# A change to a kernel

A Trainium2 kernel in Tile for eight cores. Each change is traced through the code before it is run; then its result is given, and at the end why.

## The inputs

From the reference program:

~~~python
D_MODEL = 1024
BATCH = 1
SEQ = 256
DEPTH = 2
MEM_LEN = 256
EPS = 1e-6
SB_HEADS = 8
SB_HEAD_DIM = 64
SB_WIDTH = SB_HEADS * SB_HEAD_DIM
SB_BLOCK = 128
GLA_HEADS = 4
GLA_DK = 64
GLA_DV = 128
GLA_KW = GLA_HEADS * GLA_DK
GLA_VW = GLA_HEADS * GLA_DV
GLA_GATE_RANK = 16
GLA_GATE_TAU = 16.0
GLA_CHUNK = 64
CA_HEADS = 4
CA_HEAD_DIM = 128
CA_WIDTH = CA_HEADS * CA_HEAD_DIM
N_BRANCH = 3
IN_SPLITS = (SB_WIDTH, SB_WIDTH, SB_WIDTH, GLA_KW, GLA_KW, GLA_VW, GLA_GATE_RANK, GLA_VW, CA_WIDTH, N_BRANCH * D_MODEL)
IN_WIDTH = 3 * SB_WIDTH + 2 * GLA_KW + 2 * GLA_VW + GLA_GATE_RANK + CA_WIDTH + N_BRANCH * D_MODEL
D_FF = 2816
N_EXPERTS = 8
TOP_K = 2
D_FF_EXPERT = 3584
N_DENSE = (DEPTH + 1) // 2
N_MOE = DEPTH // 2
kernel_name = 'hybrid_sb_gla_memxattn_moe_trunk'
_drawn_inputs = setup_float32
def setup_float32(seed: int = 0) -> dict:
    key = jax.random.key(0)
    ks = jax.random.split(key, 24)
    f32 = jnp.float32
    L = DEPTH
    def nrm(k, shape, fan_in):
        return jax.random.normal(k, shape, f32) * (fan_in ** -0.5)
    def gain(k, shape):
        return 1.0 + 0.1 * jax.random.normal(k, shape, f32)
    return {
        'x': jax.random.normal(ks[0], (BATCH, SEQ, D_MODEL), f32),
        'mem': jax.random.normal(ks[1], (BATCH, MEM_LEN, D_MODEL), f32),
        'mix_norm_g': gain(ks[2], (L, D_MODEL)),
        'w_in': nrm(ks[3], (L, D_MODEL, IN_WIDTH), D_MODEL),
        'sb_q_g': gain(ks[4], (L, SB_HEAD_DIM)),
        'sb_k_g': gain(ks[5], (L, SB_HEAD_DIM)),
        'gla_a_up': nrm(ks[6], (L, GLA_GATE_RANK, GLA_KW), GLA_GATE_RANK),
        'gla_a_b': 0.1 * jax.random.normal(ks[7], (L, GLA_KW), f32),
        'gla_o_g': gain(ks[8], (L, GLA_DV)),
        'ca_q_g': gain(ks[9], (L, CA_HEAD_DIM)),
        'ca_k_g': gain(ks[10], (L, CA_HEAD_DIM)),
        'mem_norm_g': gain(ks[11], (L, D_MODEL)),
        'w_mem_kv': nrm(ks[12], (L, D_MODEL, 2 * CA_WIDTH), D_MODEL),
        'w_br_sb': nrm(ks[13], (L, SB_WIDTH, D_MODEL), SB_WIDTH),
        'w_br_gla': nrm(ks[14], (L, GLA_VW, D_MODEL), GLA_VW),
        'w_br_ca': nrm(ks[15], (L, CA_WIDTH, D_MODEL), CA_WIDTH),
        'w_out': nrm(ks[16], (L, D_MODEL, D_MODEL), D_MODEL),
        'ffn_norm_g': gain(ks[17], (L, D_MODEL)),
        'ff_w_gate_up': nrm(ks[18], (N_DENSE, D_MODEL, 2 * D_FF), D_MODEL),
        'ff_w_down': nrm(ks[19], (N_DENSE, D_FF, D_MODEL), D_FF),
        'moe_w_router': nrm(ks[20], (N_MOE, D_MODEL, N_EXPERTS), D_MODEL),
        'moe_w_gate_up': nrm(ks[21], (N_MOE, N_EXPERTS, D_MODEL, 2 * D_FF_EXPERT), D_MODEL),
        'moe_w_down': nrm(ks[22], (N_MOE, N_EXPERTS, D_FF_EXPERT, D_MODEL), D_FF_EXPERT),
    }
def setup_float32(seed=0):
    import zlib
    import numpy as np
    out = dict(_drawn_inputs(seed))
    spreads = {}
    factors = {'ca_q_g': 2.844}
    for name, (base, spread) in spreads.items():
        noise = np.random.default_rng([zlib.crc32(name.encode()), seed]).standard_normal(out[name].shape)
        drawn = base * np.exp(spread * noise) if base else spread * noise
        out[name] = __import__('jax').numpy.asarray(drawn.astype(out[name].dtype))
    for name, factor in factors.items():
        out[name] = (out[name] * factor).astype(out[name].dtype)
    return out
def setup_inputs():
    return {k: jnp.asarray(v).astype(jnp.bfloat16) for k, v in setup_float32(0).items()}
~~~

## The kernel

This version passes the check below. Parts that the changes do not touch are left out, as marked.

~~~python
import ml_dtypes
import numpy as np
import concourse.bass as bass
import concourse.tile as tile
from concourse import mybir
F32 = mybir.dt.float32
BF = mybir.dt.bfloat16
ACT = mybir.ActivationFunctionType
OP = mybir.AluOpType
AX = mybir.AxisListType
ALL8 = ("core_a", "core_b", "hbm")
GROUPS = [list(range(8))]
# ... lines 13 to 25 left out
def _const_bf():
# ... lines 27 to 29 left out
    parts = [
        ("ident", (s == t) * 1.0),
# ... lines 32 to 34 left out
        ("lt", (s < t) * 1.0),
        ("glam", ((s // 64 == t // 64) & (s <= t)) * 1.0),
# ... lines 37 to 40 left out
    for name, p in parts:
        CB[name] = o
        o += p.shape[1]
    return np.concatenate([p for _, p in parts], axis=1).astype(ml_dtypes.bfloat16)
# ... lines 45 to 53 stand in the diff
    def keep(i):
        return tc.keep_in_program_order(i) if pinned[0] else i
    class Pinned:
        def __init__(self, eng):
# ... lines 58 to 61 left out
    V = Pinned(nc.vector)
    M = Pinned(nc.tensor)
    def table(name):
        t = nc.scalar.preload_act_table_set(name)
        for i in tab[1]:
            tc.add_manual_dep(t.ins, i.ins.name, order, reason="function table order")
        tab[0], tab[1] = t, []
    def act(*a, **k):
        i = nc.scalar.activation(*a, **k)
        tc.add_manual_dep(i.ins, tab[0].ins.name, order, reason="function table order")
        tab[1].append(i)
        return keep(i)
    table("natural_log_exp_and_others")
    ctx = nc.allow_non_contiguous_dma(reason="small parameter and column-slice loads")
# ... lines 76 to 80 left out
    P = sb.__enter__()
# ... lines 82 to 96 left out
    psm = tc.psum_pool(name="ps", bufs=1)
    PS = psm.__enter__()
    turn = [0]
    def ps(shape, dtype=F32, tag=None):
        if tag is None:
            tag = ["pg", "pq", "pr", "pd"][turn[0] % 4]
            turn[0] += 1
        return PS.tile(shape, dtype, tag=tag, name=tag, bufs=1)
    def ps512(n=512, tag=None):
        return ps([128, n], tag=tag)
    def sync_after(i, anchor):
        tc.add_manual_dep(i.ins, anchor.ins.name, mybir.DependencyInfo(mybir.DependencyClass.Sync, mybir.DependencyReason.DATA),
                          reason="placed behind its anchor")
# ... lines 110 to 122 stand in the diff
    scant = P.tile([128, 4, 64], F32, name="scant")
    nc.gpsimd.memset(scant[:], 1.0)
    nc.gpsimd.memset(scant[:, :, 0:1], 0.0)
# ... lines 126 to 129 left out
    for a in range(2):
        nc.scalar.dma_start(out=xt[:, a, :], in_=ins["x"][0, a * 128:a * 128 + 128, :])
    nc.scalar.dma_start(out=cb[:, 0:128], in_=cbd[:, 0:128])
    def C(name, rows=128, base=0):
        if name in CM:
            return cm[base:base + rows, CM[name][0] * 128:CM[name][0] * 128 + 128]
        return cb[base:base + rows, CB[name]:CB[name] + 128]
    scanm = scant[:].rearrange("p a b -> p (a b)")
    iota = cb[:, CB["iota"]:CB["iota"] + CAP]
# ... lines 139 to 165 stand in the diff
    def dma(eng, out, in_, after=None):
        d = eng.dma_start(out=out, in_=in_)
        for a in after or ():
            tc.add_manual_dep(d.ins, a.ins.name, mybir.DependencyInfo(mybir.DependencyClass.Sync, mybir.DependencyReason.DATA),
                              reason="keeps bulk loads off the DMA queues until an exchange is out")
        return d
    def multi(l, c0, c1, n, off, w):
        return w_in[l, :, c0:c1].rearrange("(k p) (s c) -> p k s c", p=128, s=n)[:, :, :, bass.ds(off, w)]
# ... lines 174 to 177 left out
    def load_win(l, ws, after=None):
        win = slot(ws, [128, 8, WM], BF, f"win{l}")
        dma(nc.sync, win[:, :, 640:656], kpc(w_in[l, :, 2560:2576]), after)
        dma(nc.sync, win[:, :, 576:640], kpc(w_in[l, :, bass.ds(2576 + pid * 64, 64)]), after)
        for s in range(2):
            dma(nc.sync, win[:, :, s * 64:s * 64 + 64], kpc(w_in[l, :, bass.ds(s * 512 + pid * 64, 64)]), after)
        if l == 0:
            nc.sync.dma_start(out=memt[:], in_=ins["mem"][0].rearrange("(a p) d -> p a d", p=128))
            nc.sync.dma_start(out=cb[:, 128:CW], in_=cbd[:, 128:CW])
        dma(nc.sync, win[:, :, 448:576], kpc(w_in[l, :, bass.ds(3088 + h4 * 128, 128)]), after)
        if l == 0:
            B0.load_mem()
        for s in range(2):
            dma(nc.sync, win[:, :, 320 + s * 64:384 + s * 64], kpc(w_in[l, :, bass.ds(1536 + s * 256 + h4 * 64, 64)]), after)
        dma(nc.sync, win[:, :, 128:192], kpc(w_in[l, :, bass.ds(1024 + pid * 64, 64)]), after)
# ... lines 193 to 195 left out
    class Blob:
# ... lines 197 to 203 left out
        def load_mem(self, after=None):
            dma(nc.sync, self.wmem[:, :, 0:128], kpc(ins["w_mem_kv"][self.l, :, bass.ds(h4 * 128, 128)]), after)
            dma(nc.sync, self.wmem[:, :, 128:192], kpc(ins["w_mem_kv"][self.l, :, bass.ds(512 + pid * 64, 64)]), after)
        def load_gates(self, after=None):
            for b in range(3):
                dma(nc.sync, self.wg[:, b], kpc(w_in[self.l, :, bass.ds(3600 + b * 1024 + pid * 128, 128)]), after)
        def load_out(self, after=None):
# ... lines 211 to 225 left out
    def piece_gu(u, part, kh):
# ... lines 227 to 229 left out
        return guw[u][:, kh * 4:kh * 4 + 4, part, :], kpc(ins["moe_w_gate_up"][0, 0, kh * 512:kh * 512 + 512, part * 3584 + j * 128:part * 3584 + (j + n) * 128])
    def piece_dn(k, a, b):
        if k not in dnw:
            dnw[k] = slot(8 + k, [128, 7, 1024], BF, f"dn{k}")
        return dnw[k][:, a:b, :], ins["moe_w_down"][0, 0, (k * 7 + a) * 128:(k * 7 + b) * 128, :].rearrange("(j p) d -> p j d", p=128)
# ... lines 235 to 241 left out
    def moe_load(us, after=None):
        while pieces and us > 0.3:
            f, args, t = pieces.pop(0)
            us -= t
            o, i = f(*args)
            dma(nc.sync, o, i, after)
    B0 = Blob(0, 1)
    B1 = Blob(1, 9)
    win0 = load_win(0, 0)
    xo = slot(4, [32, 1024], BF, "xo", 12288)
    nc.sync.dma_start(out=xo[:], in_=ins["x"][0, bass.ds(pid * 32, 32), :])
    B0.load_gates()
# ... lines 254 to 272 stand in the diff
        act(o, o, ACT.Exp, scale=-0.5)
    def rowss(src, nm):
        ss = P.tile([128, 2], F32, name=f"ss_{nm}")
        junk = slot(5, [128, 1024], BF, f"junk_{nm}", 8192)
        junk2 = slot(5, [128, 1024], BF, f"junk2_{nm}", 10240)
        act(junk[:], src[:, 0, :], ACT.Square, accum_out=ss[:, 0:1])
        V.scalar_tensor_tensor(junk2[:], src[:, 1, :], 1.0, src[:, 1, :], OP.mult, OP.mult, accum_out=ss[:, 1:2])
        rs = P.tile([128, 2], F32, name=f"rs_{nm}")
        return ss, rs
    def norm_x(dst):
        ss, rs = rowss(xt, "x")
        rsqrt(rs[:], ss[:], 1.0 / 1024)
        xn = slot(4, [128, 2, 1024], BF, "n_x", 8192)
        V.tensor_scalar(xn[:, 0, :], xt[:, 0, :], rs[:, 0:1], None, OP.mult)
        V.tensor_scalar(xn[:, 1, :], xt[:, 1, :], rs[:, 1:2], None, OP.mult)
        pts = [ps([128, 2, 256], BF, tag) for tag in ("pq", "pr", "pd", "pg")]
        for a in range(2):
            for k in range(8):
                M.transpose(pts[k // 2][:, k % 2, a * 128:a * 128 + 128], xn[:, a, k * 128:k * 128 + 128], C("ident"))
        for k in range(8):
            if k % 2 == 0:
                V.tensor_scalar(dst[:, k, :], pts[k // 2][:, k % 2, :], prm0[:, k:k + 1], None, OP.mult)
            else:
                act(dst[:, k, :], pts[k // 2][:, k % 2, :], ACT.Copy, scale=prm0[:, k:k + 1])
    def exchange(dst, src, **kw):
        dst_ap = dst[:]
        src = src if isinstance(src, bass.AP) else src[:]
        with tc.collective(replica_groups=GROUPS, shared_outs=[dst_ap], sems=1) as cc:
            (r,) = cc.sems
            inc = cc.remote_dma_broadcast_einops(dst_ap, src, remote_sem=r, **kw)
            cc.wait_inc(r, inc, acquire=[dst_ap])
# ... lines 304 to 317 stand in the diff
    mraw = slot(4, [128, 8, 256], BF, "mraw")
    def residual():
        px = ps([128, 8, 32], BF, "pq")
# ... lines 321 to 339 stand in the diff
        for k in range(8):
# ... lines 341 to 351 stand in the diff
        pk = pkn[:, 0, :]
        for k in range(8):
            M.matmul(pk, wmem[:, k, 0:128], mT[l][:, k, :], start=k == 0, stop=k == 7, skip_group_check=True)
        kc = P.tile([128, 256], BF, name=f"kc{l}")
        sq = P.tile([128, 256], BF, name=f"sqk{l}", tag="sqk")
        act(sq[:], pk, ACT.Square)
        for a in range(2):
            for k in range(8):
                M.matmul(pv[:, a, :], mT[l][:, k, a * 128:a * 128 + 128], wmem[:, k, 128:192], start=k == 0, stop=k == 7, skip_group_check=True)
        M.matmul(pkn[:, 1, :], C("o128"), sq[:], start=True, stop=False, skip_group_check=True)
        for a in range(2):
            M.matmul(pkn[:, 1, a * 128:a * 128 + 128], ebc[:, a, :], C("ident"), start=False, stop=a == 1, skip_group_check=True)
# ... lines 364 to 370 stand in the diff
        memkv[l] = (kc, mv)
    def mixer(l, hT, win, B, hook_o, hook_y):
        wg, wbr, wo = B.wg, B.wbr, B.wo
        T = lambda shape, dt, nm: T_at(shape, dt, nm, f"{nm}_{l}")
        pinned[0] = True
        ra2 = ps([128, 2, 256], tag="pa")
        p_ra = ra2[:, 0, :]
        p_sb = ps512(256, "pb")
        p_g = ps512(256, "pc")
        p_ca = ps512(256, "pd")
        pn = ps([128, 2, 256], tag="pr")
        p_la = ps512(256, "pg")
        def proj(dst, o, m, k0=0, k1=8):
            for k in range(k0, k1):
                M.matmul(dst, win[:, k, o:o + m], hT(k), start=k == 0, stop=k == 7, skip_group_check=True)
        osend = T([64, 3, 256], BF, "osend")
        sq = P.tile([128, 256], BF, name=f"sqs{l}", tag="sqk")
        rs = P.tile([128, 256], F32, name=f"rss{l}", tag="rsk")
        t1 = T([128, 256], F32, "t1")
        t2 = T([128, 256], F32, "t2")
# ... lines 391 to 427 stand in the diff
        Ex = T([128, 256], F32, "Ex")
# ... lines 429 to 440 stand in the diff
        V.tensor_tensor(ki[:], p_g[64:128, :], Ex[64:128, :], OP.mult)
        dec = Ex[0:64, :].rearrange("p (n c) -> p n c", c=64)[:, :, 63:64]
# ... lines 443 to 469 stand in the diff
        proj_v(1)
        act(za[:], za[:], ACT.Exp, scale=-1.0)
# ... lines 472 to 575 stand in the diff
        hook_y(anc[-2:])
        warm(6, anc[-2:])
        return yrecv
# ... lines 579 to 585 stand in the diff
            inc = cc.remote_dma_broadcast_einops(yrecv[:], ysend[:].rearrange("p s m t -> p s (m t)"), remote_sem=r,
                                                 rearrange="R p S f -> S p R f")
            cc.wait_inc(r, inc, acquire=[yrecv[:]])
    last = [None]
    def add_and_norm(yrecv, gcol, nm, want_f32=False):
        p = ps([128, 8, 32])
        nc.tensor.matmul(p[:], identf, xres[:], start=True, stop=False)
        for r in range(8):
            nc.tensor.matmul(p[:].rearrange("p k t -> p (k t)"), C("ident"), yrecv[:, r, :], start=False, stop=r == 7)
        sq = P.tile([128, 8, 32], BF, name=f"hsq_{nm}", tag="hsq")
        act(sq[:], p[:], ACT.Square)
        xg = P.tile([128, 8, 32], F32, name=f"xg_{nm}", tag="xg")
        gp = prm if gcol >= 16 else prm0
        nc.vector.tensor_tensor(xg[:], p[:], gp[:, gcol:gcol + 8].unsqueeze(2).to_broadcast([128, 8, 32]), OP.mult)
        nc.vector.tensor_copy(xres[:], p[:])
        pm = ps([128, 32])
        for k in range(8):
            nc.tensor.matmul(pm[:], C("o1024"), sq[:, k, :], start=k == 0, stop=k == 7)
        rs = P.tile([128, 32], F32, name=f"hrs_{nm}", tag="hrs")
        act(rs[:], pm[:], ACT.Ln, bias=epsc[:])
        lr = act(rs[:], rs[:], ACT.Exp, scale=-0.5)
        if not want_f32:
            warm(6, lr)
# ... lines 609 to 617 stand in the diff
        hr = P.tile([128, 8, 256], BF, name=f"hr_{nm}", tag="hT")
        exchange(hr, h[:].rearrange("p k t -> p (k t)"), repeat="R p f -> S p R f")
        v = hr[:].rearrange("p r (k t) -> p r k t", k=8)
        if contig:
            hc = P.tile([128, 8, 256], BF, name=f"hc_{nm}", tag="ysend")
# ... lines 623 to 629 left out
    def hT0f(k, a=None):
        return hT0[:, k, :] if a is None else hT0[:, k, a * 128:a * 128 + 128]
    def silu_mul(dst, pg, pu, n, w, nm):
# ... lines 633 to 639 stand in the diff
    win1 = load_win(1, 8, [last[0]])
    moe_load(4.0, [last[0]])
    hid = slot(3, [128, 3, 256], BF, "hid0", 6144)
    for j in range(3):
        n = 128 if j < 2 else 96
        pg = ps512(256)
        pu = ps512(256)
        for k in range(8):
            nc.tensor.matmul(pg[0:n, :], ffgu[:, k, j * 128:j * 128 + n], hT(k), start=k == 0, stop=k == 7)
        for k in range(8):
            nc.tensor.matmul(pu[0:n, :], ffgu[:, k, 352 + j * 128:352 + j * 128 + n], hT(k), start=k == 0, stop=k == 7)
        silu_mul(hid[0:n, j, :], pg[0:n, :], pu[0:n, :], n, 256, f"ff{j}")
    ys = P.tile([128, 8, 8, 32], BF, name="ys_f0", tag="ysend")
    anc = []
    for m2 in range(4):
        p = ps([128, 2, 256])
        for mm in range(2):
            m = m2 * 2 + mm
# ... lines 658 to 660 left out
        anc += evac_y(ys, p, m2)
    table("natural_log_exp_and_others")
    yr = P.tile([128, 8, 256], BF, name="yr_f0", tag="yrecv")
    exchange_y(yr, ys)
    moe_load(2.0, anc[-2:])
    warm(4, anc[-2:])
    mem_kv(1, ps([128, 2, 64], tag="pr"))
    wr_b = P.tile([128, 8, 8], BF, name="wrb")
    nc.gpsimd.dma_start(out=wr_b[:], in_=ins["moe_w_router"][0].rearrange("(k p) e -> p k e", p=128))
    wr = P.tile([128, 8, 8], F32, name="wr")
    nc.gpsimd.tensor_copy(wr[:], wr_b[:])
    h1 = add_and_norm(yr, 8, "m1")
# ... lines 673 to 690 stand in the diff
    nc.vector.reciprocal(es[:], es[:])
    hs = P.tile([32, 1032], BF, name="hs", tag="hs")
    wts = nc.vector.tensor_scalar(hs[:, 1024:1032], em[:], es[:], None, OP.mult)
# ... lines 694 to 700 stand in the diff
            anc = act(hs[:, 512:1024], pt[:].rearrange("p a b -> p (a b)"), ACT.Copy)
    table("silu_and_others")
    hg = P.tile([128, 2, 1032], BF, name="hgr", tag="yrecv")
    exchange(hg, hs, repeat="R (a b) f -> S (R a) b f", sizes={"b": 2})
    moe_load(1e6, [anc, wts])
    own = hg[:, :, bass.ds(1024 + pidv, 1)].rearrange("p a b -> p (a b)")
# ... lines 707 to 710 left out
    pp = ps([128, 2])
    nc.tensor.matmul(pp[:], C("lt"), mkb[:], start=True, stop=False, skip_group_check=True)
    nc.tensor.matmul(pp[:, 1:2], C("ones"), mkb[:, 0:1], start=False, stop=True, skip_group_check=True)
    pos = P.tile([128, 2], F32, name="pos")
    nc.vector.scalar_tensor_tensor(pos[:], pp[:], 1.0, mk[:], OP.add, OP.mult)
    cmb = P.tile([128, 2], F32, name="cmb")
    nc.vector.tensor_copy(cmb[:], own)
    pcn = ps([1, 1])
    for b in range(2):
        nc.tensor.matmul(pcn[:], mkb[:, b:b + 1], C("ones")[:, 0:1], start=b == 0, stop=b == 1)
    cnt = P.tile([1, 1], mybir.dt.int32, name="cnt")
    nc.vector.tensor_copy(cnt[:], pcn[:])
    def moe_block(base, nm):
# ... lines 724 to 733 left out
        for k4 in range(2):
            pt = ps([128, 4, cap])
# ... lines 736 to 746 left out
        for u in range(12):
            _, off, n, j = gu[u]
            pg = ps([128, n, cap])
# ... lines 750 to 758 left out
            nc.tensor.transpose(pwp[:, b, :], pw[:, b, :], C("ident"))
        pwT = P.tile([cap, 2, 128], BF, name=f"pwT_{nm}", tag="pwT")
        nc.vector.tensor_copy(pwT[:], pwp[:])
        py = [ps([128, 4, cap], tag="pa"), ps([128, 4, cap], tag="pb")]
        for j in range(28):
            for m in range(8):
                nc.tensor.matmul(py[m // 4][:, m % 4, :], dnw[j // 7][:, j % 7, m * 128:m * 128 + 128], hd[:, j, :],
                                 start=j == 0 and m % 4 == 0, stop=j == 27, skip_group_check=True)
        yT = P.tile([128, 8, cap], BF, name=f"yT_{nm}", tag="yT")
        nc.vector.tensor_copy(yT[:, 0:4, :], py[0][:])
        act(yT[:, 4:8, :], py[1][:], ACT.Copy)
        yp = ps([cap, 1024], BF)
        y = P.tile([cap, 1024], BF, name=f"y_{nm}", tag="hs")
        for m in range(8):
            nc.tensor.transpose(yp[:, m * 128:m * 128 + 128], yT[:, m, :], C("ident"))
        nc.vector.tensor_copy(y[:, 0:512], yp[:, 0:512])
        act(y[:, 512:1024], yp[:, 512:1024], ACT.Copy)
        for hf in range(2):
            for b in range(2):
                p = ps512()
                nc.tensor.matmul(p[:], pwT[:, b, :], y[:, hf * 512:hf * 512 + 512], start=True, stop=True)
                o = yt[:, b, hf * 512:hf * 512 + 512]
                if base:
                    nc.vector.tensor_tensor(o, o, p[:], OP.add)
                elif b == 0:
                    nc.vector.tensor_copy(o, p[:])
                else:
                    act(o, p[:], ACT.Copy)
    pfin = [ps([32, 512], tag="pc"), ps([32, 512], tag="pz")]
# ... lines 788 to 794 stand in the diff
    nv = nc.values_load(cnt[0:1, 0:1], engines=(E.PE, E.Activation, E.DVE), min_val=0, max_val=256)
    with tc.If(nv > CAP, preferred_fallthrough_block=False):
        for i in range(1, -(-256 // CAP)):
            moe_block(i * CAP, f"x{i}")
    yr = P.tile([128, 2, 1024], BF, name="ytr", tag="hT")
    exchange(yr, yt, rearrange="R (S p) b f -> S (R p) b f")
    oo = P.tile([32, 1024], BF, name="oo", tag="hs")
    for hf in range(2):
        p = pfin[hf]
        for b in range(2):
            nc.tensor.matmul(p[:], cb[:, CB["sel"] + 32 * b:CB["sel"] + 32 * b + 32], yr[:, b, hf * 512:hf * 512 + 512], start=False, stop=b == 1, skip_group_check=True)
        if hf == 0:
            nc.vector.tensor_copy(oo[:, 0:512], p[:])
        else:
            act(oo[:, 512:1024], p[:], ACT.Copy)
# ... lines 810 to 816 left out
~~~

## The check

Each version is built for the chip and then run in the instruction-level simulator with its race detector on. The run must end, and the outputs must be finite and agree with the reference within bounds. A version can fail by a data race, a semaphore race, a deadlock, NaN or inf, wrong values, a read of memory that it has not written, or a refusal by the build. The simulator fills memory that was never written with NaN and refuses most reads of bytes that still belong to an earlier tile. Tile gives a tile its slot at its first write; tiles of one tag take their slots in the order in which the code first writes them, while other ready work may be reordered; a deadlock over slots is found when the kernel is built.

## Change 1, to the kernel above

~~~diff
--- before.py
+++ after.py
@@ -45,9 +45,7 @@
 def kernel(tc, ins, outs):
     nc = tc.nc
     out = outs[0]
-    pid = nc.sync.partition_id()
     pidv = nc.vector.partition_id()
-    h4 = pid // 2
     order = mybir.DependencyInfo(mybir.DependencyClass.NoSync, mybir.DependencyReason.DATA)
     tab = [None, []]
     pinned = [False]
@@ -110,13 +108,17 @@
     def warm(n, anchor):
         junk = ps([128, 512], tag="pz")
         for _ in range(n):
-            m = nc.tensor.matmul(junk[:], cm[:, 0:128], cm[:], start=True, stop=True)
+            m = M.matmul(junk[:], cm[:, 0:128], cm[:], start=True, stop=True)
             for a in anchor if isinstance(anchor, list) else [anchor]:
                 sync_after(m, a)
     xt = slot(4, [128, 2, 1024], BF, "xt")
     memt = slot(4, [128, 2, 1024], BF, "memt", 4096)
     cb = P.tile([128, CW], BF, name="cb")
     cm = P.tile([128, 512], BF, name="cm")
+    prow0 = P.tile([16, 128], BF, name="prow0")
+    prow = P.tile([64, 128], BF, name="prow")
+    nc.vector.memset(prow[:], 0.0)
+    aupall = P.tile([16, 2, 256], BF, name="aupall", tag="hs")
     CM = {"o1024": (0, 1 / 1024), "o128": (1, 1 / 128), "ones": (2, 1.0), "nones": (3, -1.0)}
     for o, v in CM.values():
         nc.gpsimd.memset(cm[:, o * 128:o * 128 + 128], v)
@@ -139,27 +141,20 @@
     signc = signt[:]
     identf = idf[:]
     nc.gpsimd.tensor_copy(idf[:], cb[:, 0:128])
-    prow0 = P.tile([16, 128], BF, name="prow0")
-    prow = P.tile([64, 128], BF, name="prow")
-    nc.vector.memset(prow[:], 0.0)
+    for dup in range(2):
+        nc.sync.dma_start(out=prow[0:8, dup * 64:dup * 64 + 64], in_=ins["gla_a_b"][:, :].rearrange("l (h c) -> (l h) c", c=64))
+    nc.sync.dma_start(out=prow[52:54, 0:64], in_=ins["sb_q_g"][:, :])
+    nc.sync.dma_start(out=aupall[:], in_=ins["gla_a_up"][:, :, :].rearrange("l r c -> r l c"))
+    pid = nc.sync.partition_id()
+    h4 = pid // 2
     nc.scalar.dma_start(out=prow0[:, :], in_=ins["mix_norm_g"][:, :].rearrange("l (k p) -> (l k) p", p=128))
+    nc.gpsimd.dma_start(out=prow[8:12, 0:64], in_=ins["gla_o_g"][:, :].rearrange("l (h c) -> (l h) c", c=64))
+    nc.gpsimd.dma_start(out=prow[52:54, 64:128], in_=ins["sb_k_g"][:, :])
+    nc.gpsimd.dma_start(out=prow[48:50, :], in_=ins["ca_q_g"][:, :])
     nc.gpsimd.dma_start(out=prow[16:32, :], in_=ins["mem_norm_g"][:, :].rearrange("l (k p) -> (l k) p", p=128))
+    nc.gpsimd.dma_start(out=prow[50:52, :], in_=ins["ca_k_g"][:, :])
     nc.gpsimd.dma_start(out=prow[32:48, :], in_=ins["ffn_norm_g"][:, :].rearrange("l (k p) -> (l k) p", p=128))
-    nc.gpsimd.dma_start(out=prow[48:50, :], in_=ins["ca_q_g"][:, :])
-    nc.gpsimd.dma_start(out=prow[50:52, :], in_=ins["ca_k_g"][:, :])
-    nc.gpsimd.dma_start(out=prow[52:54, 0:64], in_=ins["sb_q_g"][:, :])
-    nc.gpsimd.dma_start(out=prow[52:54, 64:128], in_=ins["sb_k_g"][:, :])
-    pidg = nc.gpsimd.partition_id()
-    h4g = pidg // 2
-    prow2 = P.tile([32, 128], BF, name="prow2")
-    nc.vector.memset(prow2[:], 0.0)
-    nc.gpsimd.dma_start(out=prow2[0:2, 0:64], in_=ins["gla_a_b"][:, bass.ds(h4g * 64, 64)])
-    nc.gpsimd.dma_start(out=prow2[0:2, 64:128], in_=ins["gla_a_b"][:, bass.ds(h4g * 64, 64)])
-    nc.gpsimd.dma_start(out=prow2[2:4, 0:64], in_=ins["gla_o_g"][:, bass.ds((pidg % 2) * 64, 64)])
     aup = P.tile([16, 2, 128], BF, name="aup")
-    for dup in range(2):
-        nc.gpsimd.dma_start(out=aup[:, :, dup * 64:dup * 64 + 64],
-                            in_=ins["gla_a_up"][:, :, bass.ds(h4g * 64, 64)].rearrange("l r c -> r l c"))
     w_in = ins["w_in"]
     oth = h4 * 128 + (1 - pid % 2) * 64
     WM = 656
@@ -254,19 +249,24 @@
     B0.load_out()
     ffgu = slot(2, [128, 8, 704], BF, "ffgu")
     ffd = slot(3, [128, 3, 1024], BF, "ffd")
-    def load_ff(after):
+    def load_ffgu(after):
         for hh in range(2):
             dma(nc.sync, ffgu[:, :, hh * 352:hh * 352 + 352], kpc(ins["ff_w_gate_up"][0, :, bass.ds(hh * 2816 + pid * 352, 352)]), after)
+    def load_ffd(after):
         dma(nc.sync, ffd[:, 0:2, :], ins["ff_w_down"][0, 0:256, :].rearrange("(j p) d -> p j d", p=128), after)
         dma(nc.sync, ffd[0:96, 2, :], ins["ff_w_down"][0, 256:352, :], after)
-    load_ff(None)
-    moe_load(3.2)
+    load_ffgu(None)
     prm0 = P.tile([128, 16], F32, name="prm0")
     pps0 = ps([128, 16], BF)
-    nc.tensor.transpose(pps0[:], prow0[:], C("ident", 16)[:, 0:16])
+    pinned[0] = True
+    warm(8, [])
+    M.transpose(pps0[:], prow0[:], C("ident", 16)[:, 0:16])
+    pinned[0] = False
     nc.vector.tensor_copy(prm0[:], pps0[:])
     prm = P.tile([128, 64], F32, name="prm")
     epsc = P.tile([128, 1], F32, name="epsc")
+    one = P.tile([128, 1], F32, name="one")
+    nc.vector.memset(one[:], 1.0)
     nc.vector.memset(epsc[:], EPS)
     def rsqrt(o, i, scale=1.0):
         act(o, i, ACT.Ln, bias=epsc[0:o.shape[0], :], scale=scale)
@@ -304,14 +304,20 @@
     hT0 = P.tile([128, 8, 256], BF, name="hT0", tag="hT")
     pinned[0] = True
     norm_x(hT0)
-    pps = ps([128, 64], BF, "pq")
-    M.transpose(pps[:], prow[:], C("ident", 64)[:, 0:64])
-    V.tensor_copy(prm[:], pps[:])
+    mem_stat = rowss(memt, "m")
     qg = P.tile([128, 8], F32, name="qg")
     nc.vector.memset(qg[:], 1.0)
-    V.tensor_copy(qg[:, 0:2], prm[:, 52:54])
-    V.tensor_scalar(qg[0:64, 0:2], prm[0:64, 52:54], 0.125, None, OP.mult)
-    V.tensor_scalar(qg[:, 2:4], prm[:, 48:50], 128.0 ** -0.5, None, OP.mult)
+    warm(5, [])
+    def params():
+        pps = ps([128, 64], BF, "pg")
+        M.transpose(pps[:], prow[:], C("ident", 64)[:, 0:64])
+        V.tensor_copy(prm[:], pps[:])
+        V.tensor_copy(qg[:, 0:2], prm[:, 52:54])
+        V.tensor_scalar(qg[0:64, 0:2], prm[0:64, 52:54], 0.125, None, OP.mult)
+        V.scalar_tensor_tensor(qg[:, 2:4], prm[:, 48:50], 128.0 ** -0.5, prm[:, 50:52], OP.mult, OP.mult)
+        hv = pidv // 2
+        V.tensor_copy(prm2[:, 0:2].unsqueeze(2), prm[:, 0:8].rearrange("p (l h) -> p l h", l=2)[:, :, bass.ds(hv, 1)])
+        V.tensor_copy(prm2[0:64, 2:4].unsqueeze(2), prm[0:64, 8:12].rearrange("p (l h) -> p l h", l=2)[:, :, bass.ds(pidv % 2, 1)])
     memkv = {}
     xres = P.tile([128, 8, 32], F32, name="xres")
     mT = [slot(5, [128, 8, 256], BF, f"mT{l}", l * 4096) for l in range(2)]
@@ -321,19 +327,21 @@
         for k in range(8):
             M.transpose(px[:, k, :], xo[:, k * 128:k * 128 + 128], C("ident", 32)[:, 0:32])
         V.tensor_copy(xres[:], px[:])
-    ssm, rsm = [None], [None]
+    ssm, rsm = [mem_stat[0]], [mem_stat[1]]
     ebc = P.tile([128, 2, 128], BF, name="ebc")
-    def mem_ss():
-        ssm[0], rsm[0] = rowss(memt, "m")
     def mem_rs():
         rsqrt(rsm[0][:], ssm[0][:], 1.0 / 1024)
         V.tensor_scalar(ebc[:], ssm[0][:].unsqueeze(2).to_broadcast([128, 2, 128]), EPS / 1024, EPS * EPS, OP.mult, OP.add)
+    mpt = {}
     def mem_T(h):
         pt = ps([128, 4, 256], BF, ("pq", "pz")[h])
         for kk in range(4):
             for a in range(2):
                 k = h * 4 + kk
                 M.transpose(pt[:, kk, a * 128:a * 128 + 128], memt[:, a, k * 128:k * 128 + 128], C("ident"))
+        mpt[h] = pt
+    def mem_evac(h):
+        pt = mpt[h]
         V.tensor_copy(mraw[:, h * 4:h * 4 + 2, :], pt[:, 0:2, :])
         act(mraw[:, h * 4 + 2:h * 4 + 4, :], pt[:, 2:4, :], ACT.Copy)
     def mem_gain():
@@ -341,11 +349,10 @@
             V.tensor_scalar(mT[0][:, k, :], mraw[:, k, :], prm[:, 16 + k:17 + k], None, OP.mult)
         for k in range(8):
             nc.gpsimd.tensor_scalar(mT[1][:, k, :], mraw[:, k, :], prm[:, 24 + k:25 + k], None, OP.mult)
-    prm2 = P.tile([128, 32], F32, name="prm2")
-    def params2():
-        pps2 = ps([128, 32], BF, "pg")
-        M.transpose(pps2[:], prow2[:], C("ident", 32)[:, 0:32])
-        V.tensor_copy(prm2[:], pps2[:])
+    prm2 = P.tile([128, 4], F32, name="prm2")
+    def head_up():
+        for dup in range(2):
+            V.tensor_copy(aup[:, :, dup * 64:dup * 64 + 64], aupall[:, :, bass.ds(pidv // 2 * 64, 64)])
     def mem_kv(l, pv):
         wmem = (B0, B1)[l].wmem
         pkn = ps([128, 2, 256], tag="pq")
@@ -364,7 +371,7 @@
         rs = P.tile([128, 256], F32, name=f"rsk{l}", tag="rsk")
         act(rs[:], pkn[:, 1, :], ACT.Ln)
         act(rs[:], rs[:], ACT.Exp, scale=-0.5)
-        V.scalar_tensor_tensor(kc[:], pk, prm[:, 50 + l:51 + l], rs[:], OP.mult, OP.mult)
+        V.scalar_tensor_tensor(kc[:], pk, qg[:, 2 + l:3 + l], rs[:], OP.mult, OP.mult)
         mv = P.tile([128, 2, 64], BF, name=f"mv{l}")
         for a in range(2):
             V.tensor_scalar(mv[:, a, :], pv[:, a, :], rsm[0][:, a:a + 1], None, OP.mult)
@@ -391,37 +398,47 @@
         gaT = T([16, 256], BF, "gaT")
         proj(p_ra[0:80, :], 576, 80)
         V.tensor_copy(gaT[:], p_ra[64:80, :])
-        proj(p_sb[:], 0, 128)
-        act(sq[:], p_sb[:], ACT.Square)
+        er = T([64, 256], F32, "er")
+        act(er[:], p_ra[0:64, :], ACT.Exp, scale=-1.0)
+        nc.gpsimd.tensor_scalar(er[:], er[:], 1.0, None, OP.add)
+        nc.gpsimd.tensor_tensor(er[:], one[0:64, :].to_broadcast([64, 256]), er[:], OP.divide)
         if l == 0:
-            params2()
-            mem_T(0)
+            head_up()
+            proj(p_sb[:], 0, 128)
+            params()
             p_la = ps512(256, "pg")
+        else:
+            proj(p_sb[:], 0, 128, 0, 5)
         ab = prm2[:, l:l + 1]
         M.matmul(p_la[:], aup[:, l, :], gaT[:], start=True, stop=True)
-        act(t1[:], p_la[:], ACT.Abs, bias=ab)
-        V.tensor_scalar(t2[:], p_la[:], ab, 0.0, OP.add, OP.min)
-        proj(p_ca[:], 448, 128, 0, 4)
+        if l:
+            proj(p_sb[:], 0, 128, 5, 8)
+        act(sq[:], p_sb[:], ACT.Square)
+        V.tensor_scalar(t2[:], p_la[:], ab, 30.0, OP.add, OP.min)
+        if l == 0:
+            mem_T(0)
+        else:
+            proj(p_ca[:], 448, 128, 0, 4)
         M.matmul(pn[:, 0, :], C("bd64"), sq[:], start=True, stop=True, skip_group_check=True)
-        proj(p_ca[:], 448, 128, 4, 8)
-        act(t1[:], t1[:], ACT.Exp, scale=-1.0)
+        act(t1[:], t2[:], ACT.Exp)
         act(rs[:], pn[:, 0, :], ACT.Ln, bias=epsc[:])
         act(t1[:], t1[:], ACT.Ln, bias=1.0)
         act(rs[:], rs[:], ACT.Exp, scale=-0.5)
         if l == 0:
+            mem_evac(0)
             mem_T(1)
-            mem_gain()
+            mem_evac(1)
+            mem_rs()
+            proj(p_ca[:], 448, 128, 0, 4)
+        proj(p_ca[:], 448, 128, 4, 8)
         sqc = T([128, 256], BF, "sqc")
         qc = T([128, 256], BF, "qc")
-        act(sqc[:], p_ca[:], ACT.Square)
-        act(qc[:], p_ca[:], ACT.Copy, scale=qg[:, 2 + l:3 + l])
-        if l == 0:
-            mem_ss()
-            mem_rs()
+        act(qc[:], p_ca[:], ACT.Copy)
+        nc.gpsimd.tensor_tensor(sqc[:], qc[:], qc[:], OP.mult)
         proj(p_g[:], 320, 128, 0, 4)
+        proj(p_g[:], 320, 128, 4, 8)
         for a in range(2):
             M.matmul(pn[:, 1, a:a + 1], sqc[:, a * 128:a * 128 + 128], C("o128")[:, 0:1], start=True, stop=True, skip_group_check=True)
-        proj(p_g[:], 320, 128, 4, 8)
         rsc = T([128, 2], F32, "rsc")
         rsqrt(rsc[:], pn[:, 1, 0:2])
         cum = T([128, 256], F32, "cum")
@@ -429,12 +446,14 @@
         V.tensor_tensor(t2[:], t2[:], t1[:], OP.subtract)
         V.tensor_tensor_scan(cum[:], scanm, t2[:], 0.0, OP.mult, OP.add)
         act(Ex[:], cum[:], ACT.Exp, scale=signc)
+        if l == 0:
+            mem_gain()
+        sr = T([64, 256], F32, "sr")
+        V.scalar_tensor_tensor(sr[:], p_ra[0:64, :], prm2[0:64, 2 + l:3 + l], er[:], OP.mult, OP.mult)
         qT = T([64, 256], BF, "qT")
         kT = T([64, 256], BF, "kT")
         for o, a, b in [(qT[:], 0, 64), (kT[:], 64, 128)]:
             V.scalar_tensor_tensor(o, p_sb[a:b], qg[a:b, l:l + 1], rs[a:b, :], OP.mult, OP.mult)
-        er = T([64, 256], F32, "er")
-        act(er[:], p_ra[0:64, :], ACT.Exp, scale=-1.0)
         qd = T([64, 256], BF, "qd")
         ki = T([64, 256], BF, "ki")
         ke = T([64, 704], BF, "ke")
@@ -443,27 +462,29 @@
         kA = ke[:, 0:384].rearrange("p (n c) -> p n c", c=128)[:, :, 0:64]
         kB = ke[:, 64:704].rearrange("p (n c) -> p n c", c=320)[:, :, 0:64]
         V.tensor_tensor(kA, ki[:, 0:192].rearrange("p (n c) -> p n c", c=64), dec[:, 0:3].to_broadcast([64, 3, 64]), OP.mult)
-        V.tensor_tensor(kB, kA[:, 0:2], dec[:, 1:3].to_broadcast([64, 2, 64]), OP.mult)
-        V.tensor_scalar(ke[:, 320:384], ke[:, 64:128], Ex[0:64, 191:192], None, OP.mult)
+        nc.gpsimd.tensor_tensor(kB, kA[:, 0:2], dec[:, 1:3].to_broadcast([64, 2, 64]), OP.mult)
+        nc.gpsimd.tensor_scalar(ke[:, 320:384], ke[:, 64:128], Ex[0:64, 191:192], None, OP.mult)
         V.scalar_tensor_tensor(qd[:], p_g[0:64, :], 0.125, Ex[0:64, :], OP.mult, OP.mult)
         vt = T([128, 2, 192], BF, "vt")
-        if l == 0:
-            residual()
         p_v = ps([128, 512], tag="pz")
         def proj_v(a):
             for k in range(8):
                 M.matmul(p_v[:, a * 192:a * 192 + 192], hT(k, a), win[:, k, 128:320], start=k == 0, stop=k == 7, skip_group_check=True)
-        if l == 0:
-            mem_kv(0, p_v[:, 384:512].rearrange("p (a c) -> p a c", a=2))
-        kc, mv = memkv[l]
         z = ps([128, 384], tag="pg")
         M.matmul(z[:, 0:128], C("ident"), C("maskb"), start=True, stop=False, skip_group_check=True)
         M.matmul(z[:, 256:384], C("ident"), C("maskb"), start=False, stop=False, skip_group_check=True)
-        proj_v(0)
+        if l:
+            proj_v(0)
+            act(vt[:, 0, :], p_v[:, 0:192], ACT.Copy)
         M.matmul(z[:, 0:256], kT[:, 0:128], qT[:, :], start=False, stop=False, skip_group_check=True)
         M.matmul(z[:, 256:384], kT[:, 128:256], qT[:, 128:256], start=False, stop=True, skip_group_check=True)
         za = T([128, 384], F32, "za")
         act(za[:], z[:], ACT.Abs)
+        if l == 0:
+            mem_kv(0, pn[:, 1, 128:256].rearrange("p (a c) -> p a c", a=2))
+            proj_v(0)
+            act(vt[:, 0, :], p_v[:, 0:192], ACT.Copy)
+        kc, mv = memkv[l]
         p_sc = ps([128, 2, 256], tag="pd")
         for a in range(2):
             M.matmul(p_sc[:, a, :], qc[:, a * 128:a * 128 + 128], kc[:], start=True, stop=True)
@@ -472,104 +493,110 @@
         mx = T([128, 2], F32, "mx")
         V.tensor_reduce(mx[:], p_sc[:], AX.X, OP.max, negate=True)
         V.tensor_tensor(mx[:], mx[:], rsc[:], OP.mult)
-        act(za[:], za[:], ACT.Ln, bias=1.0)
-        V.tensor_copy(vt[:].rearrange("p a c -> p (a c)"), p_v[:, 0:384])
+        act(vt[:, 1, :], p_v[:, 192:384], ACT.Copy)
         p_s = ps([128, 2, 128], tag="pb")
         p_kt = ps([128, 4, 64], BF, "pc")
         kit = T([128, 4, 64], BF, "kit")
         for i, o in enumerate((0, 64, 320, 256)):
             M.transpose(p_kt[:, i, :], ke[:, o:o + 128], C("ident", 64)[:, 0:64])
         act(kit[:], p_kt[:], ACT.Copy)
+        act(za[:], za[:], ACT.Ln, bias=1.0)
         for a in range(2):
             M.matmul(p_s[:, a, :], ki[:, a * 128:a * 128 + 128], qd[:, a * 128:a * 128 + 128], start=True, stop=True)
         sg = T([128, 3, 256], F32, "sg")
         pgt = ps([128, 2, 256], tag="pq")
-        def gates(i0, i1):
-            for i in range(i0, i1):
+        done = [0]
+        def gates(n):
+            for i in range(done[0], done[0] + n):
                 b, k = i // 8, i % 8
                 M.matmul(pgt[:, b, :] if b < 2 else ra2[:, 1, :], wg[:, b, k, :], hT(k), start=k == 0, stop=k == 7, skip_group_check=True)
+            done[0] += n
         if l:
-            gates(0, 6)
+            gates(3)
+        scT = T([128, 2, 128], BF, "scT")
+        V.tensor_tensor(scT[:], p_s[:], C("glam").unsqueeze(1).to_broadcast([128, 2, 128]), OP.mult)
         p_kv = ps([64, 3, 128], tag="pz")
         M.matmul(p_kv[:, 0, :], kit[0:64, 0, :], vt[0:64, 0, 64:192], start=True, stop=True, skip_group_check=True)
         M.matmul(p_kv[:, 1, :], kit[:, 1, :], vt[:, 0, 64:192], start=True, stop=True, skip_group_check=True)
         M.matmul(p_kv[:, 2, :], kit[:, 2, :], vt[:, 0, 64:192], start=True, stop=False, skip_group_check=True)
         M.matmul(p_kv[:, 2, :], kit[0:64, 3, :], vt[0:64, 1, 64:192], start=False, stop=True, skip_group_check=True)
+        st = T([64, 3, 128], BF, "st")
+        V.tensor_copy(st[:], p_kv[:])
+        pe = T([128, 2, 256], BF, "pe")
+        sm = T([128, 2], F32, "sm")
+        for a in range(2):
+            act(pe[:, a, :], p_sc[:, a, :], ACT.Exp, bias=mx[:, a:a + 1], scale=rsc[:, a:a + 1], accum_out=sm[:, a:a + 1])
         sp = T([128, 384], BF, "sp")
         V.scalar_tensor_tensor(sp[:], z[:], 0.0, za[:], OP.max, OP.add)
-        scT = T([128, 2, 128], BF, "scT")
-        for a in range(2):
-            V.tensor_tensor(scT[:, a, :], p_s[:, a, :], C("glam"), OP.mult)
-        pe = T([128, 2, 256], BF, "pe")
-        sm = T([128, 2], F32, "sm")
-        act(pe[:, 0, :], p_sc[:, 0, :], ACT.Exp, bias=mx[:, 0:1], scale=rsc[:, 0:1], accum_out=sm[:, 0:1])
-        st = T([64, 3, 128], BF, "st")
-        act(st[:], p_kv[:], ACT.Copy)
-        act(pe[:, 1, :], p_sc[:, 1, :], ACT.Exp, bias=mx[:, 1:2], scale=rsc[:, 1:2], accum_out=sm[:, 1:2])
+        if l:
+            gates(3)
+        p_o = ps([128, 256], tag="pc")
+        for a in range(2):
+            M.matmul(p_o[:, a * 128:a * 128 + 128], vt[:, a, 64:192], scT[:, a, :], start=a == 0, stop=False, skip_group_check=True)
+        for n in range(1, 4):
+            M.matmul(p_o[:, n * 64:n * 64 + 64], st[:, n - 1, :], qd[:, n * 64:n * 64 + 64], start=False, stop=n == 3, skip_group_check=True)
+        gsq = T([128, 256], BF, "gsq")
+        act(gsq[:], p_o[:], ACT.Square)
         M.matmul(z[:, 0:256], C("nuincl"), sp[:, 0:256], start=False, stop=False, skip_group_check=True)
         M.matmul(z[:, 128:256], C("nones"), sp[:, 256:384], start=False, stop=False, skip_group_check=True)
         M.matmul(z[:, 256:384], C("nuincl"), sp[:, 256:384], start=False, stop=True, skip_group_check=True)
         wT = T([128, 384], BF, "wT")
         act(wT[:], z[:], ACT.Exp)
-        p_o = ps([128, 256], tag="pc")
-        for a in range(2):
-            M.matmul(p_o[:, a * 128:a * 128 + 128], vt[:, a, 64:192], scT[:, a, :], start=a == 0, stop=False, skip_group_check=True)
-        for n in range(1, 4):
-            M.matmul(p_o[:, n * 64:n * 64 + 64], st[:, n - 1, :], qd[:, n * 64:n * 64 + 64], start=False, stop=n == 3, skip_group_check=True)
-        gsq = T([128, 256], BF, "gsq")
-        act(gsq[:], p_o[:], ACT.Square)
         V.reciprocal(sm[:], sm[:])
         for a in range(2):
             V.tensor_scalar(pe[:, a, :], pe[:, a, :], sm[:, a:a + 1], None, OP.mult)
-        act(er[:], er[:], ACT.Ln, bias=1.0)
-        act(er[:], er[:], ACT.Exp, scale=-1.0)
-        po = ps512(256, "pr")
-        M.matmul(po[0:64, :], vt[:, 0, 0:64], wT[:, 0:256], start=True, stop=False, skip_group_check=True)
-        M.matmul(po[0:64, 128:256], vt[:, 1, 0:64], wT[:, 256:384], start=False, stop=True, skip_group_check=True)
         p_gs = ps512(256, "pb")
         M.matmul(p_gs[:], C("o128"), gsq[:], start=True, stop=True)
+        grs = T([64, 256], F32, "grs")
+        act(grs[:], p_gs[0:64, :], ACT.Ln, bias=epsc[0:64, :])
         p_pt = ps([128, 2, 256], BF, "pd")
         for m in range(2):
             for a in range(2):
                 M.transpose(p_pt[:, m, a * 128:a * 128 + 128], pe[:, a, m * 128:m * 128 + 128], C("ident"))
-        grs = T([64, 256], F32, "grs")
-        rsqrt(grs[:], p_gs[0:64, :])
-        sr = T([64, 256], F32, "sr")
-        V.scalar_tensor_tensor(sr[:], p_ra[0:64, :], prm2[0:64, 2 + l:3 + l], er[:], OP.mult, OP.mult)
+        po = ps512(256, "pr")
+        M.matmul(po[0:64, :], vt[:, 0, 0:64], wT[:, 0:256], start=True, stop=False, skip_group_check=True)
+        M.matmul(po[0:64, 128:256], vt[:, 1, 0:64], wT[:, 256:384], start=False, stop=True, skip_group_check=True)
         pT = T([128, 2, 256], BF, "pT")
         V.tensor_copy(pT[:], p_pt[:])
+        act(grs[:], grs[:], ACT.Exp, scale=-0.5)
         po_ = T([64, 256], F32, "po_")
         V.tensor_tensor(po_[:], p_o[0:64, :], sr[:], OP.mult)
+        if l:
+            gates(2)
         p_oc = ps512(256, "pd")
         for m in range(2):
             M.matmul(p_oc[0:64, :], mv[:, m, :], pT[:, m, :], start=m == 0, stop=m == 1)
+        gates(24 - done[0])
         a_sb = act(osend[:, 0, :], po[0:64, :], ACT.Copy)
         a_gla = V.tensor_tensor(osend[:, 1, :], po_[:], grs[:], OP.mult)
         a_ca = act(osend[:, 2, :], p_oc[0:64, :], ACT.Copy)
         orecv = P.tile([128, 4, 3, 256], BF, name=f"orecv{l}", tag="hd")
         exchange(orecv, osend, repeat="R (a b) g t -> S (R a) b g t", sizes={"b": 4})
         hook_o([a_sb, a_gla, a_ca])
-        gates(6 if l else 0, 24)
         act(sg[:, 0:2, :], pgt[:], ACT.Exp, scale=-1.0)
         act(sg[:, 2, :], ra2[:, 1, :], ACT.Exp, scale=-1.0)
-        warm(4, [a_sb, a_gla, a_ca])
+        warm(8, [])
         act(sg[:], sg[:], ACT.Ln, bias=1.0)
         act(sg[:], sg[:], ACT.Exp, scale=-1.0)
-        gy = T([128, 3, 256], BF, "gy")
+        tmp = [t1, t2]
+        gy = [T([128, 256], BF, f"gy{i}") for i in range(2)]
         pbr = [ps512(256, tag) for tag in ("pg", "pb", "pc")]
         pys = [ps([128, 2, 256], tag=tag) for tag in ("pa", "pd", "pq", "pr")]
+        ysend = P.tile([128, 8, 8, 32], BF, name=f"ys_m{l}", tag="ysend")
+        anc = []
         for i, g in enumerate([1, 2, 0]):
             for b in range(4):
                 M.matmul(pbr[i][:], wbr[:, g, b, :], orecv[:, b, g, :], start=b == 0, stop=b == 3)
-            V.tensor_tensor(gy[:, i, :], sg[:, g, :], pbr[i][:], OP.mult)
-        ysend = P.tile([128, 8, 8, 32], BF, name=f"ys_m{l}", tag="ysend")
-        anc = []
-        for i in range(3):
+            V.tensor_tensor(gy[0][:] if i == 0 else tmp[i - 1][:], sg[:, g, :], pbr[i][:], OP.mult)
+        V.tensor_tensor(gy[1][:], t1[:], t2[:], OP.add)
+        for i in range(2):
             for m in range(8):
-                M.matmul(pys[m // 2][:, m % 2, :], wo[:, m * 128:m * 128 + 128], gy[:, i, :], start=i == 0 and m % 2 == 0, stop=i == 2,
+                M.matmul(pys[m // 2][:, m % 2, :], wo[:, m * 128:m * 128 + 128], gy[i][:], start=i == 0 and m % 2 == 0, stop=i == 1,
                          skip_group_check=True)
-                if i == 2 and m % 2:
+                if i and m % 2:
                     anc += evac_y(ysend, pys[m // 2], m // 2)
+        if l == 0:
+            residual()
         pinned[0] = False
         yrecv = P.tile([128, 8, 256], BF, name=f"yr_m{l}", tag="yrecv")
         exchange_y(yrecv, ysend)
@@ -579,7 +606,9 @@
     def evac_y(ysend, p, m2):
         dst = ysend[:, :, 2 * m2:2 * m2 + 2, :].rearrange("p s m t -> p m s t")
         src = p[:].rearrange("p m (s t) -> p m s t", s=8)
-        return [V.tensor_copy(dst[:, 0], src[:, 0]), act(dst[:, 1], src[:, 1], ACT.Copy)]
+        if m2 % 2 == 0:
+            return [V.tensor_copy(dst, src)]
+        return [act(dst, src, ACT.Copy)]
     def exchange_y(yrecv, ysend):
         with tc.collective(replica_groups=GROUPS, shared_outs=[yrecv[:]], sems=1) as cc:
             (r,) = cc.sems
@@ -609,9 +638,14 @@
         h = P.tile([128, 8, 32], BF, name=f"h_{nm}", tag="hloc")
         rsb = rs[:].unsqueeze(1).to_broadcast([128, 8, 32])
         if want_f32:
-            nc.vector.tensor_tensor(xg[:], xg[:], rsb, OP.mult)
-            act(h[:], xg[:], ACT.Copy)
-            return h, xg
+            pm1 = ps([32, 1])
+            for k in range(8):
+                nc.tensor.matmul(pm1[:], sq[:, k, :], C("o1024")[:, 0:1], start=k == 0, stop=k == 7)
+            rs1 = P.tile([32, 1], F32, name="rs1")
+            act(rs1[:], pm1[:], ACT.Ln, bias=epsc[0:32, :])
+            act(rs1[:], rs1[:], ACT.Exp, scale=-0.5)
+            nc.vector.tensor_tensor(h[:], xg[:], rsb, OP.mult)
+            return h, xg, rs1
         last[0] = nc.vector.tensor_tensor(h[:], xg[:], rsb, OP.mult)
         return h
     def gather_h(h, nm, contig=False):
@@ -633,7 +667,7 @@
         e = P.tile([128, 288], F32, name=f"e_{nm}", tag="silu_e", bufs=2)
         act(e[0:n, 0:w], pg, ACT.Silu)
         nc.vector.tensor_tensor(dst, e[0:n, 0:w], pu, OP.mult)
-    yr = mixer(0, hT0f, win0, B0, lambda a: (B1.load_mem(a), moe_load(2.0, a)), lambda a: moe_load(3.2, a))
+    yr = mixer(0, hT0f, win0, B0, lambda a: (load_ffd(a), B1.load_mem(a), moe_load(0.8, a)), lambda a: moe_load(3.2, a))
     h2 = add_and_norm(yr, 32, "f0")
     table("silu_and_others")
     hT = gather_h(h2, "f0")
@@ -673,18 +707,18 @@
     hT = gather_h(h1, "m1", True)
     B1.load_gates([last[0]])
     B1.load_out([last[0]])
-    moe_load(9.6, [last[0]])
+    moe_load(6.4, [last[0]])
     yr = mixer(1, hT, win1, B1, lambda a: moe_load(5.2, a), lambda a: moe_load(4.0, a))
-    h2, h2f = add_and_norm(yr, 40, "f1", want_f32=True)
+    h2, h2f, rs1 = add_and_norm(yr, 40, "f1", want_f32=True)
     plg = ps([32, 8])
     for k in range(8):
         nc.tensor.matmul(plg[:], h2f[:, k, :], wr[:, k, :], start=k == 0, stop=k == 7)
     top = P.tile([32, 8], F32, name="top")
     nc.vector.max(top[:], plg[:])
     nm1 = P.tile([32, 1], F32, name="nm1")
-    nc.vector.tensor_scalar(nm1[:], top[:, 0:1], -1.0, None, OP.mult)
+    nc.vector.scalar_tensor_tensor(nm1[:], top[:, 0:1], -1.0, rs1[:], OP.mult, OP.mult)
     el = P.tile([32, 8], F32, name="el")
-    act(el[:], plg[:], ACT.Exp, bias=nm1[:])
+    act(el[:], plg[:], ACT.Exp, bias=nm1[:], scale=rs1[:])
     es = P.tile([32, 1], F32, name="es")
     em = P.tile([32, 8], F32, name="em")
     nc.vector.scalar_tensor_tensor(em[:], plg[:], top[:, 1:2], el[:], OP.is_ge, OP.mult, accum_out=es[:])
@@ -694,7 +728,7 @@
     for hf in range(2):
         pt = ps([32, 4, 128], BF)
         for kk in range(4):
-            nc.tensor.transpose(pt[:, kk, :], h2[:, hf * 4 + kk, :], C("ident"))
+            lt = nc.tensor.transpose(pt[:, kk, :], h2[:, hf * 4 + kk, :], C("ident"))
         if hf == 0:
             nc.vector.tensor_copy(hs[:, 0:512], pt[:].rearrange("p a b -> p (a b)"))
         else:
@@ -788,7 +822,7 @@
     for hf in range(2):
         for kk in range(4):
             mf = nc.tensor.matmul(pfin[hf][:, kk * 128:kk * 128 + 128], xres[:, hf * 4 + kk, :], identf, start=kk == 0, stop=False, skip_group_check=True)
-            sync_after(mf, wts)
+            tc.add_manual_dep(mf.ins, lt.ins.name, order, reason="PE order")
     yt = P.tile([128, 2, 1024], BF, name="yt", tag="ysend")
     moe_block(0, "a")
     E = mybir.EngineType
~~~

### Trace

1. The hunks in order.
- `pid`/`h4` move below the constants.
- `warm` uses `M` (tag pz).
- `prow0`, `prow` and the memset move up. `aupall` [16,2,256] is new, tag "hs".
- Parameter DMAs: `prow2`, `pidg` and `h4g` go. `prow` rows 0:8 and 8:12 now carry the GLA bias and output gain.
- `load_ff` is split, and the early `moe_load(3.2)` goes.
- `warm(8, [])` and a pinned `prow0` transpose are added, and `one` [128,1].
- `rowss(memt)` moves up, and `params()` (pg) replaces `params2()`.
- `mem_T` is split from `mem_evac`. `prm2` shrinks to [128,4], and `head_up` fills `aup`.
- `kc` takes its gain from `qg`.
- Mixer: `er` moves to GpSimd, log-sigmoid is rewritten, and mem and gate work is reordered over pa..pz. `mem_kv(0)` gets `pn[:,1,128:256]`. `gy` becomes two tiles, with `t1`/`t2` reused. `residual()` moves to the end.
- `evac_y` returns one instruction per call.
- `add_and_norm` returns an unscaled `xg` and `rs1`; the router uses `rs1`.
- `mf` is ordered after `lt`. Load budgets shrink.

2. Parameters. Does every `prm` column still have a writer? The memset of `prow` covers [64,128].
- Rows 0:8 come from `"l (h c) -> (l h) c"` with c=64, giving 2*4 rows, written to both halves.
- Rows 8:12 come from the [2,128] gain as 2*2 rows, half 0:64.
- Rows 16:32, 32:48, 48:50, 50:52 and 52:54 follow. Rows 12:16 and 54:64 stay zero.

After the transpose, `prm[:, 0:8]` viewed "p (l h)" with l=2 and `bass.ds(hv, 1)` picks column l*4+pid//2. For core 7 that is columns 3 and 7. `prm[0:64, 8:12]` picks 8+2l+pid%2, for core 7 columns 9 and 11. Output and input are both [.,2,1]. These are the bytes `prow2` held, and `prm2[:, l]` and `prm2[0:64, 2+l]` keep their meaning.

3. Is `prm2` written before `ab` is read? In mixer 0, `params()` precedes `M.matmul(p_la...)` and `V.tensor_scalar(t2[:], p_la[:], ab, 30.0, ...)`. `prm2` is assigned after `def params` but before the mixer call, so the closure finds it. `head_up` precedes the matmul reading `aup`. For core 7 the slice begins at 192 and ends at 256, inside `aupall`. The offset comes from `pidv` on the Vector engine, as in the existing `own`.

4. Tag "hs". `aupall` takes 1024 bytes and `hs` [32,1032] BF takes 2064, so the tag does not grow. `aupall` is written first and last read in `head_up`; `hs`, `y` and `oo` follow. Closed.

5. PSUM start of the kernel. `pps0` takes pg, the first of the rotation, and the first warm takes pz. `norm_x` takes pq, pr, pd, pg; its pg write waits for the `prm0` copy, which depends on `pps0` alone. `warm(5, [])` reuses pz and nothing reads junk. `cm` was filled by the GpSimd memsets. An empty anchor list runs no `sync_after`.

6. Mixer 0 banks, by PE order: `p_ra` pa, `p_sb` pb, `pps` pg, `p_la` pg, `mem_T(0)` pq, `pn` pr, `mem_T(1)` pz, `p_ca` pd, `p_g` pc. The first `p_la` tile on pg is never written, and it is replaced after `params()`, so it claims no slot. `pps` is emptied by `V.tensor_copy(prm...)` before `p_la` needs pg. `mem_evac(0)` and `mem_evac(1)` stand before `pkn` (pq) and `p_v` (pz).

Is there a cycle among ACT, V and PE? `mem_evac` needs `mem_T` only. `mem_gain` on V needs `mraw` and `prm`. `mem_kv(0)` needs `mT[0]` and `ebc`, both earlier in V order. No edge runs backward.

7. `mem_kv(0, pn[:, 1, 128:256]...)`: does its `start` damage live data? `pn[:,0,:]` was read by the `rs` Ln and `pn[:,1,0:2]` by the `rsc` Ln, both issued earlier. The PSUM page of the Trainium skill says `first_mm` clears bits, not data, so even a late read keeps its values, and Tile serialises two engines on one bank. The two `pv` groups run one after another on disjoint columns. `po` takes pr after `mv` has been read out.

8. `mraw` occupies slot 4 bytes 0..4095, over `xt`, whose readers are `rowss` and `norm_x`, both earlier. `memt` sits at 4096..8191 and is untouched. `xo` sits at 12288..14335 and is now read late, in `residual()`. Between its old and new place come `load_ffd` (slot 3), `B1.load_mem` (Blob at 9) and `moe_load(0.8)`. The last pops at least one piece. That first piece was formerly issued before `norm_x`, while `xo` was also live. The slot table of `piece_gu` is left out, so this closes only that far. `T_at` is left out too.

9. Log-sigmoid: t2=min(x+b,30), t1=ln(1+exp(t2)), t2-t1 = -ln(1+exp(-x)) for x up to 30. exp(30) is about 1e13, finite. `er` becomes 1/(1+exp(-r)), the same sigmoid as the old Ln/Exp pair. All its operands are in SBUF, so GpSimd's lack of PSUM access is respected: `p_ra` is read by ACT and V only. `sqc` also reads `qc`, not PSUM. The Trainium skill does not say whether GpSimd takes divide.

10. Cross attention: the q gain and scale move into `qg[:, 2:4]` = q_g*k_g/sqrt(128), applied to `kc`. The product q.k is unchanged, and `rsc` is still from ungained q.

11. `ke`: kA writes 0:64, 128:192, 256:320; kB writes 64:128 and 384:448; the scalar op writes 320:384. The transposes read [0,128), [64,192), [320,448), [256,384), all written. The cross-engine edges are Tile's.

12. Attention tail. `p_v` finishes its reads in `act(vt[:, 1, :]...)` before `p_kv` takes pz. `p_kt` is read by `kit` before `p_o` takes pc; `p_s` by `scT` before `p_gs` takes pb; `p_sc` by `pe` before `p_pt` takes pd. V issues `scT`, `st`, `sp`; PE issues `p_o` and then the `nuincl` products; ACT issues `gsq` and then `wT`. Each wait points to an earlier issue.

13. Gates at l=1: 3, 3, 2, then 24-8=16. Group b=0 ends at i=7, before `start` for b=1 at i=8, and no other matmul touches pq meanwhile. At l=0 the counter is 0 and all 24 run. `p_ra` was already read by `sr`, and b=2 writes only `ra2[:, 1, :]`.

14. `gy`: i=0 to `gy[0]`, i=1 to `t1`, i=2 to `t2`, then `gy[1]`=t1+t2. Both were last read at the subtract and the scan. In `pys`, `start` fires at i=0 for even m; odd m overwrites on clear bits; i=1 accumulates; evacuation follows odd m with i=1. Both columns are complete then. `px` reuses pq after `evac_y` of `pys[2]`, and `xres` is written before `add_and_norm` reads it.

15. `evac_y` gives four anchors in total, and `anc[-2:]` is m2=2 and m2=3. Destination and source are both [128,2,8,32].

16. Router: `rs1` [32,1] comes from `sq` against a 1/1024 column. exp(rs1*g - rs1*max) equals the old value, and positive scaling preserves `is_ge`. `pm1` shifts the rotation by one; `plg` and the two `pt` tiles take three distinct tags.

17. `mf` needs `xres` and `identf`, tracked as data, plus a NoSync edge on PE to `lt`, which is issued earlier. pc and pz are idle then.

18. Nothing found fails. The riskiest access is the late read of `xo` in `residual()`, with only one expert piece issued in between; next is GpSimd divide. `V.tensor_copy(xres[:], px[:])` ahead of `exchange_y` closes the order. The forecast is a pass, with the doubt on the left-out slot map.

Verdict before the run: it passes the check (chance of passing: 77 in 100).

### Result

The version was refused by the build.

~~~text
AssertionError: tensor_tensor on nc.gpsimd: divide with in0 dt.float32, in1 dt.float32 and out dt.float32 has no Pool-engine datapath: with a floating-point out the Pool engine runs only pow, or add, subtract and mult on floating-point inputs (neuron-cc: NCC_IBIR766 "the Pool engine only supports pow/add/subtract/mult for float TensorTensor", or NCC_IXCG966 / NCC_IXCG083 when in0 is a 32- or 64-bit integer); use nc.vector.tensor_tensor
~~~

## Trying a fix

The build refuses an elementwise instruction on the Pool engine: `divide` with `in0`, `in1` and output all float32. For a `tensor_tensor` with a floating-point output that engine runs only pow, or add, subtract and mult on floating-point inputs. The line is `nc.gpsimd.tensor_tensor(er[:], one[0:64, :].to_broadcast([64, 256]), er[:], OP.divide)`, which the change added in the mixer; `one` and `er` are both F32 tiles. Step 9 of the trace names this divide and leaves its legality open, and step 18 ranks it second. The preceding Pool add is legal, as are the Pool products for `sqc`, `kB` and `ke`, so no other printed line repeats the slip. A repair must supply 1/(1+exp(-r)) before `sr` reads `er`. `V.reciprocal`, already used on F32 for `sm`, does so directly before `sr`, its only reader; `one` then has no use.

~~~diff
--- before.py
+++ after.py
@@ -266,6 +266,4 @@
     prm = P.tile([128, 64], F32, name="prm")
     epsc = P.tile([128, 1], F32, name="epsc")
-    one = P.tile([128, 1], F32, name="one")
-    nc.vector.memset(one[:], 1.0)
     nc.vector.memset(epsc[:], EPS)
     def rsqrt(o, i, scale=1.0):
@@ -402,5 +400,4 @@
         act(er[:], p_ra[0:64, :], ACT.Exp, scale=-1.0)
         nc.gpsimd.tensor_scalar(er[:], er[:], 1.0, None, OP.add)
-        nc.gpsimd.tensor_tensor(er[:], one[0:64, :].to_broadcast([64, 256]), er[:], OP.divide)
         if l == 0:
             head_up()
@@ -450,4 +447,5 @@
             mem_gain()
         sr = T([64, 256], F32, "sr")
+        V.reciprocal(er[:], er[:])
         V.scalar_tensor_tensor(sr[:], p_ra[0:64, :], prm2[0:64, 2 + l:3 + l], er[:], OP.mult, OP.mult)
         qT = T([64, 256], BF, "qT")
~~~

The Pool engine keeps only the float add on `er`; the reciprocal runs on the Vector engine between that add and `sr`. The add needs only ACT's `er` Exp, issued much earlier, so the pinned Vector order gains no backward wait. The sigmoid is unchanged and one small tile goes. The remaining risk is a fault that the refusal hid: the late read of `xo` and the places behind `T_at` rest on lines left out. A pass is expected, with that doubt. Chance of passing: 76 in 100.

The patched version passed the check.

The run confirms that the build accepts the Vector reciprocal and that the patched version passes; it was not run on a chip. The patch cures the fault. It gives up the Pool engine's share of the division, which now takes a place in the pinned Vector order. The reciprocal could stand at another place in that order between the Pool add and `sr`. The late read of `xo` raised nothing in this run.

## Why change 1 failed

The deciding rule comes from the message: for a `tensor_tensor` on the Pool engine, legality depends on the ALU operation together with the dtypes, and a floating-point divide is outside it. The build stops there, before any simulation. Before the change these lines were protected because the sigmoid was formed on the Scalar engine, with `act(er[:], er[:], ACT.Ln, bias=1.0)` and `act(er[:], er[:], ACT.Exp, scale=-1.0)`.

On a chip. The build refuses this version, so no program exists and nothing reaches a chip.

The trace in hindsight. Step 9 met the deciding line and left it open. It checked the memory of the operands and the value of the formula, but not whether the operation is legal on that engine. Step 18 named "GpSimd divide" as a risk, then forecast a pass, treating the open question as a minor doubt.

The printed code gave a warning. The change introduces the only `OP.divide` shown; the reciprocals shown are `nc.vector.reciprocal(es[:], es[:])` and `V.reciprocal(sm[:], sm[:])`, both on Vector, and the other new two-tensor Pool operations shown use `OP.mult`. That hints at the limit without proving it.

Step 8 is right on order: `hook_o`, with `load_ffd`, `B1.load_mem` and `moe_load(0.8)`, runs between the old and the new place of `residual()`. It left the late read of `xo` open because the slot table is not printed. The patched version keeps that placement, and its run raised nothing there. Step 18 therefore ranked the two risks the wrong way round, with `xo` ahead of the divide. Its "only one expert piece" is also unsupported, since step 8 had established at least one and the cost of a piece is not printed.

To carry over. When a change moves an elementwise operation to GpSimd, check the ALU operation together with its input and output dtypes, not only that the operands are in SBUF: a float32 `tensor_tensor` with `OP.divide` is refused there; in this kernel a reciprocal on Vector replaces it.
